# A change to a kernel

A Trainium2 kernel in Tile for eight cores. Each change is traced through the code before it is run; then its result is given, and at the end why.

## The inputs

From the reference program:

~~~python
D_MODEL = 1024
BATCH = 1
SEQ = 512
DEPTH = 2
N_META = 16
BLOCK_Q = 128
N_HEADS_SB = 8
N_HEADS_FOX = 8
HEAD_DIM = D_MODEL // (N_HEADS_SB + N_HEADS_FOX)
D_SB = N_HEADS_SB * HEAD_DIM
D_FOX = N_HEADS_FOX * HEAD_DIM
D_IN_ATTN = 3 * D_SB + 3 * D_FOX + N_HEADS_FOX
D_FF = 2816
POOL_WINDOWS = (2, 4, 8, 16)
N_POOL_GROUPS = len(POOL_WINDOWS)
POOL_GROUP = D_MODEL // N_POOL_GROUPS
RMS_EPS = 1e-6
N_EVEN = (DEPTH + 1) // 2
N_ODD = DEPTH // 2
kernel_name = "hybrid_stickbreak_fox_pool_macaron"
_drawn_inputs = setup_float32
def setup_float32(seed: int = 0) -> dict:
    key = jax.random.key(0)
    ks = jax.random.split(key, 20)
    f32 = jnp.float32
    nrm = lambda k, shp, s: jax.random.normal(k, shp, f32) * s
    return {
        "x": nrm(ks[0], (BATCH, SEQ, D_MODEL), 1.0),
        "meta_tokens": nrm(ks[1], (N_META, D_MODEL), 1.0),
        "g_ffn1": 1.0 + nrm(ks[2], (DEPTH, D_MODEL), 0.02),
        "w_ffn1_in": nrm(ks[3], (DEPTH, D_MODEL, 2 * D_FF), D_MODEL ** -0.5),
        "w_ffn1_out": nrm(ks[4], (DEPTH, D_FF, D_MODEL), D_FF ** -0.5),
        "g_mix": 1.0 + nrm(ks[5], (DEPTH, D_MODEL), 0.02),
        "g_ffn2": 1.0 + nrm(ks[6], (DEPTH, D_MODEL), 0.02),
        "w_ffn2_in": nrm(ks[7], (DEPTH, D_MODEL, 2 * D_FF), D_MODEL ** -0.5),
        "w_ffn2_out": nrm(ks[8], (DEPTH, D_FF, D_MODEL), D_FF ** -0.5),
        "w_attn_in": nrm(ks[9], (N_EVEN, D_MODEL, D_IN_ATTN), D_MODEL ** -0.5),
        "b_forget": 2.0 + nrm(ks[10], (N_EVEN, N_HEADS_FOX), 0.1),
        "w_attn_out": nrm(ks[11], (N_EVEN, D_SB + D_FOX, D_MODEL), (D_SB + D_FOX) ** -0.5),
        "w_pool": nrm(ks[12], (N_ODD, N_POOL_GROUPS, POOL_GROUP, POOL_GROUP), POOL_GROUP ** -0.5),
        "pool_scale": 1.0 + nrm(ks[13], (N_ODD, D_MODEL), 0.02),
        "g_final": 1.0 + nrm(ks[14], (D_MODEL,), 0.02),
    }
def setup_float32(seed=0):
    import zlib
    import numpy as np
    out = dict(_drawn_inputs(seed))
    spreads = {}
    factors = {'g_ffn1': 4.646,
     'g_mix': 3.177,
     'g_ffn2': 5.957,
     'b_forget': 49.592,
     'pool_scale': 18.685,
     'g_final': 8.22}
    for name, (base, spread) in spreads.items():
        noise = np.random.default_rng([zlib.crc32(name.encode()), seed]).standard_normal(out[name].shape)
        drawn = base * np.exp(spread * noise) if base else spread * noise
        out[name] = __import__('jax').numpy.asarray(drawn.astype(out[name].dtype))
    for name, factor in factors.items():
        out[name] = (out[name] * factor).astype(out[name].dtype)
    return out
def setup_inputs():
    return {k: jnp.asarray(v).astype(jnp.bfloat16) for k, v in setup_float32(0).items()}
~~~

## The kernel

This version passes the check below. Parts that the changes do not touch are left out, as marked.

~~~python
from concourse import mybir
import concourse.bass as bass
G8 = [list(range(8))]
ACT = mybir.ActivationFunctionType
ALU = mybir.AluOpType
AX = mybir.AxisListType
BF = mybir.dt.bfloat16
F32 = mybir.dt.float32
TH = 264
OWN = 33
HALO = 15
EXT = OWN + HALO
# ... lines 13 to 18 stand in the diff
        "w_ffn1_out": (None, c8, None),
        "w_ffn2_out": (None, c8, None),
    }
class K:
    def __init__(self, tc, ins, outs):
        self.tc, self.nc, self.ins, self.out = tc, tc.nc, ins, outs[0]
        self.alt = 0
    def pt(self, shape, dt, name, tag=None):
        if tag is None:
            return self.ph.tile(shape, dt, name=name)
        return self.ph.tile(shape, dt, name=name, tag=tag, bufs=2)
    def phase(self, name):
        return self.tc.tile_pool(name=name, bufs=1, reuse_waits="tile")
# ... lines 32 to 37 stand in the diff
        pool = self.psx if aux else self.psm
        return pool.tile([128, n], dt, name=name, tag="x" if aux else "m")
    def evac(self, out, in_, scale=None):
        nc = self.nc
        self.alt ^= 1
        if self.alt:
            if scale is None:
                nc.scalar.copy(out, in_)
            else:
                nc.scalar.activation(out, in_, ACT.Copy, scale=scale)
        else:
            if scale is None:
                nc.vector.tensor_copy(out, in_)
            else:
                nc.vector.tensor_scalar(out, in_, scale, None, ALU.mult)
    def consts(self):
        nc = self.nc
        self.ident = self.sb([128, 128], BF, "ident")
        self.identf = self.sb([128, 128], F32, "identf")
        self.ones = self.sb([128, 128], BF, "ones")
        self.onesf = self.sb([128, 128], F32, "onesf")
        self.mones = self.sb([128, 128], BF, "mones")
        self.mtri = self.sb([128, 128], BF, "mtri")
# ... lines 61 to 68 stand in the diff
        nc.vector.memset(zero[:], 0.0)
        nc.vector.memset(self.ones[:], 1.0)
        nc.vector.memset(self.mones[:], -1.0)
        def sel(out, in_, fill, mult, step, op, base=0):
            g.affine_select(out[:], in_[:], [[step, 128]], op, fill, base=base, channel_multiplier=mult)
        sel(self.ident, zero, 1.0, 1, -1, ALU.not_equal)
        sel(self.identf, zero, 1.0, 1, -1, ALU.not_equal)
        sel(self.mtri, self.mones, 0.0, 1, -1, ALU.is_ge)
        sel(self.trif, self.onesf, 0.0, -1, 1, ALU.is_ge)
        sel(self.nm_sb, zero, NEG, -1, 1, ALU.is_gt)
# ... lines 79 to 186 stand in the diff
        nc = self.nc
        n = min(128, FF - 128 * m)
        s = self.sb([128, TH], BF, f"s{key}{m}", tag="sil")
        if tanh:
            t = self.sb([128, TH], F32, f"t{key}{m}", tag="tnh")
            nc.scalar.activation(t[0:n], gp[0:n, 0:TH], ACT.Tanh, scale=0.5)
            nc.vector.scalar_tensor_tensor(s[0:n], t[0:n], 1.0, gp[0:n, 0:TH], ALU.add, ALU.mult)
# ... lines 194 to 266 stand in the diff
            (recv,) = cc.sems
# ... lines 268 to 302 stand in the diff
    def qkv(self, h, hn):
        nc, wa = self.nc, self.wa
        out = []
        for k in range(2):
            p = self.ps(f"qk{h}{k}")
            for c in range(8):
                nc.tensor.matmul(p[:, 0:TH], wa[:, c, 128 * k:128 * k + 128], hn[:, :, c, :], start=c == 0, stop=c == 7)
            t = self.pt([128, TH], BF, f"qkT{h}{k}")
            self.evac(t[:], p[:, 0:TH], 0.125 if k == 0 else None)
            out.append(t)
        hc = self.pt([128, 8, TH], BF, f"hc{h}")
        for lo, eng in ((0, nc.vector), (5, nc.gpsimd)):
            hi = 5 if lo == 0 else 8
            eng.tensor_copy(hc[:, lo:hi, :].rearrange("p c (r j) -> p c r j", j=OWN), hn[:, :, lo:hi, :].rearrange("p r c j -> p c r j"))
        v = self.pt([128, 3, 128], BF, f"v{h}")
        fl = self.pt([128, 3], F32, f"fl{h}")
        nc.vector.memset(fl[:], 0.0)
        for i, (a, b) in enumerate(CH):
            n = (b - a) * OWN
            p = self.ps(f"v{h}{i}")
            for c in range(8):
                nc.tensor.matmul(p[0:n, 0:129], hc[:, c, a * OWN:b * OWN], wa[:, c, 256:385], start=c == 0, stop=c == 7)
            self.evac(v[0:n, i, :], p[0:n, 0:128])
            nc.vector.tensor_scalar(fl[0:n, i:i + 1], p[0:n, 128:129], self.bf[0:n], None, ALU.add)
        self.qT[h], self.kT[h], self.v[h], self.fl[h] = out[0], out[1], v, fl
    def forget_act(self, h):
        nc = self.nc
        nl = self.pt([128, 3], F32, f"nl{h}")
        nc.scalar.activation(nl[:], self.fl[h][:], ACT.Softplus, scale=-1.0)
        nc.vector.tensor_tensor(nl[:], nl[:], self.valid[:], ALU.mult)
        self.nl[h] = nl
    def forget(self, h):
        nc = self.nc
        nl = self.nl[h]
        p = self.ps(f"fc{h}", aux=True)
        steps = [(self.trif, nl[0:99, 0:3], 0, 3), (self.onesf, nl[0:99, 0:2], 1, 3), (self.onesf, nl[0:99, 0:1], 2, 3)]
        if h:
            tot = self.pt([128, 3], F32, "totA")
            nc.vector.tensor_reduce(tot[:, 0:1], self.nl[0][:], AX.X, ALU.add)
            nc.vector.tensor_copy(tot[:, 1:2], tot[:, 0:1])
            nc.vector.tensor_copy(tot[:, 2:3], tot[:, 0:1])
            steps.append((self.onesf, tot[0:99, 0:3], 0, 3))
        for k, (l, r, a, b) in enumerate(steps):
            nc.tensor.matmul(p[0:99, a:b], l[0:99, 0:99], r, start=k == 0, stop=k == len(steps) - 1, skip_group_check=True)
        cc = self.pt([128, 3], F32, f"cc{h}")
        nc.vector.tensor_copy(cc[0:99], p[0:99, 0:3])
        pb = self.ps(f"fb{h}", aux=True)
        for i, (a, b) in enumerate(CH):
# ... lines 351 to 357 left out
    def attn(self, hq, hn):
# ... lines 359 to 373 left out
        for hk, i, s0, n in chunks:
            p, t0, W = zmm("z", hk, i, s0, n, True)
            sp = self.pt([128, TH], BF, f"sp{hq}{hk}{i}")
# ... lines 377 to 413 left out
        def fox2(i):
            _, t0, n, mx, pr = fx[i]
# ... lines 416 to 418 left out
            for hk in range(hq + 1):
                pp = self.ps(f"pp{hq}{i}{hk}")
                nk = i + 1 if hk == hq else 3
                for j in range(nk):
# ... lines 423 to 425 left out
                    nc.tensor.matmul(pp[0:n2, 100 * j:100 * j + n], pr[0:n, s0:s0 + n2], dg[0:n, 0:n], start=True, stop=True, skip_group_check=True)
                full = min(nk, 2)
                self.evac(pT[0:99, 3 * hk:3 * hk + full, t0:t0 + n], pp[0:99, 0:100 * full].rearrange("p (k j) -> p k j", j=100)[:, :, 0:n])
                if nk == 3:
                    self.evac(pT[0:66, 3 * hk + 2, t0:t0 + n], pp[0:66, 200:200 + n])
        yield
        fox1(0)
        stick2(0)
        yield
        fox1(1)
        stick2(1)
        yield
        fox1(2)
        stick2(2)
        yield
        for x in range(3, nch):
            stick2(x)
            fox2(x - 3)
            yield
        if nch == 3:
            for x in range(3):
                fox2(x)
            yield
        o = self.ps(f"osb{hq}", aux=True)
        for x, (hk, i, n, t0, a) in enumerate(av):
            nc.tensor.matmul(o[0:64, t0:TH], self.v[hk][0:n, i, 0:64], a[0:n, t0:TH], start=x == 0, stop=x == nch - 1, skip_group_check=True)
        nc.scalar.copy(self.oT[hq][0:64], o[0:64, 0:TH])
        o = self.ps(f"ofx{hq}", aux=True)
        ch = [(hk, i, (b - a) * OWN, a * OWN if hk == hq else 0) for hk in range(hq + 1) for i, (a, b) in enumerate(CH)]
        for x, (hk, i, n, t0) in enumerate(ch):
            nc.tensor.matmul(o[64:128, t0:TH], self.v[hk][0:n, i, 64:128], pT[0:n, 3 * hk + i, t0:TH], start=x == 0, stop=x == nch - 1, skip_group_check=True)
        nc.vector.tensor_copy(self.oT[hq][64:128], o[64:128, 0:TH])
    def o_exchange(self, h):
        nc = self.nc
        ob = self.sb([128, 8, OWN], BF, f"ob{h}")
        with self.tc.collective(replica_groups=G8, shared_outs=[ob[:]], sems=1) as cc:
            (recv,) = cc.sems
            inc = cc.remote_dma_broadcast_einops(ob[:], self.oT[h][:].rearrange("p (s j) -> p s j", j=OWN), remote_sem=recv, rearrange="R p S f -> S p R f")
            cc.wait_inc(recv, inc, acquire=[ob[:]])
        self.ob[h] = ob
    def oproj(self, h):
        nc = self.nc
        ob = self.ob[h]
        p = self.ps(f"op{h}")
        for f in range(8):
# ... lines 471 to 491 stand in the diff
            w = float(2 << g)
            for k in range(2):
                nc.vector.tensor_scalar(self.rc[0][:, 2 * g + k, :], t1[:], w, None, ALU.min)
            nc.vector.memset(self.rc[1][:, 2 * g:2 * g + 2, :], 1.0 / w)
# ... lines 496 to 526 stand in the diff
        s16 = self.pt([128, 2, EXT], F32, f"s16{h}", tag="s16")
        def add(o, i, sh):
            lo = 2 * sh - 1
            nc.vector.tensor_tensor(o[:, :, lo:EXT], i[:, :, lo:EXT], i[:, :, lo - sh:EXT - sh], ALU.add)
        add(s2, u[:], 1)
        add(s4, s2[:, 2:8], 2)
        add(s8, s4[:, 2:6], 4)
        add(s16, s8[:, 2:4], 8)
        pm = self.pt([128, 8, OWN], F32, f"pm{h}", tag="pm")
        for g, s in enumerate((s2, s4, s8, s16)):
            nc.vector.tensor_tensor(pm[:, 2 * g:2 * g + 2], s[:, 0:2, HALO:EXT], self.rc[h][:, 2 * g:2 * g + 2], ALU.mult)
        pb = self.pt([128, 8, OWN], BF, f"pb{h}", tag="pb")
        nc.vector.tensor_tensor(pb[:], pm[:], u[:, :, HALO:EXT], ALU.subtract)
        p = self.ps(f"py{h}")
        for c in range(8):
            g, mo = c // 2, c % 2
            for k in range(2):
                nc.tensor.matmul(p[:, OWN * c:OWN * c + OWN], self.wp[:, g, k, 128 * mo:128 * mo + 128], pb[:, 2 * g + k, :], start=k == 0, stop=k == 1)
# ... lines 545 to 554 stand in the diff
        ft = self.sb([OWN, 1024], BF, f"ft{h}")
        self.evac(ft[:], p[0:OWN, :])
        e = self.pt([OWN, 8, 1024], BF, f"fe{h}")
        with self.tc.collective(replica_groups=G8, shared_outs=[e[:]], sems=1) as cc:
            (recv,) = cc.sems
            inc = cc.remote_dma_broadcast_einops(e[:], ft[:], remote_sem=recv, repeat="R p f -> S p R f")
            cc.wait_inc(recv, inc, acquire=[e[:]])
        o = self.out[0]
        if h == 0:
            nc.sync.dma_start(out=o[0:17], in_=e[16:33, 0, :])
            nc.sync.dma_start(out=o[17:248].rearrange("(r j) d -> j r d", j=OWN), in_=e[:, 1:8, :])
# ... lines 566 to 588 stand in the diff
        hn = self.hn[h]
        return lambda c: hn[:, :, c, :]
    def run(self):
        nc, tc = self.nc, self.tc
        E = mybir.EngineType
# ... lines 594 to 677 stand in the diff
~~~

## The check

Each version is built for the chip and then run in the instruction-level simulator with its race detector on. The run must end, and the outputs must be finite and agree with the reference within bounds. A version can fail by a data race, a semaphore race, a deadlock, NaN or inf, wrong values, a read of memory that it has not written, or a refusal by the build. The simulator fills memory that was never written with NaN and refuses most reads of bytes that still belong to an earlier tile. Tile gives a tile its slot at its first write; tiles of one tag take their slots in the order in which the code first writes them, while other ready work may be reordered; a deadlock over slots is found when the kernel is built.

## Change 1, to the kernel above

~~~diff
--- before.py
+++ after.py
@@ -13,6 +13,8 @@
 FF = 352
 CH = [(0, 3), (3, 6), (6, 8)]
 NEG = -1.0e30
+EPS_HI = 134 / 2.0 ** 27
+EPS_LO = 1.0e-6 - EPS_HI
 def input_shard_spec():
     c8 = ("core_a", "core_b", "hbm")
     return {
@@ -32,6 +34,8 @@
     def sb(self, shape, dt, name, tag=None, bufs=None):
         if tag is None:
             return self.one.tile(shape, dt, name=name)
+        if shape[-1] in (EXT, 8 * HALO, TH + HALO):
+            return self.ph.tile(shape, dt, name=name, tag=tag, bufs=2)
         return self.rot.tile(shape, dt, name=name, tag=tag)
     def ps(self, name, dt=F32, aux=False):
         n = 512 if dt == F32 else 1024
@@ -61,8 +65,11 @@
         self.trif = self.sb([128, 128], F32, "trif")
         self.nm_sb = self.sb([128, 128], BF, "nm_sb")
         self.nm_fx = self.sb([128, 128], BF, "nm_fx")
-        self.mhalf = self.sb([128, EXT], F32, "mhalf")
-        nc.vector.memset(self.mhalf[:], -0.5)
+        self.oinv = self.sb([128, 128], BF, "oinv")
+        nc.vector.memset(self.oinv[:], 1.0 / 1024.0)
+        self.eps = self.sb([1, 2, EXT], BF, "eps")
+        nc.vector.memset(self.eps[:, 0, :], EPS_HI)
+        nc.vector.memset(self.eps[:, 1, :], EPS_LO)
         zero = self.sb([128, 128], F32, "zero")
         g = nc.gpsimd
         nc.vector.memset(self.onesf[:], 1.0)
@@ -79,108 +86,93 @@
         sel(self.nm_fx, zero, NEG, 1, -1, ALU.is_ge)
     def load_vectors(self):
         nc, ins = self.nc, self.ins
-        vt = self.sb([64, 128], BF, "vt")
-        vecs = [ins["g_ffn1"][0], ins["g_ffn1"][1], ins["g_mix"][0], ins["g_mix"][1],
-                ins["g_ffn2"][0], ins["g_ffn2"][1], ins["pool_scale"][0], ins["g_final"]]
-        names = ["f10", "f11", "m0", "m1", "f20", "f21", "ps", "fin"]
-        for i, v in enumerate(vecs):
-            eng = nc.gpsimd if i % 2 else nc.scalar
-            eng.dma_start(out=vt[8 * i:8 * i + 8, :], in_=v.rearrange("(c p) -> c p", p=128))
+        self.vt = vt = self.sb([64, 128], BF, "vt")
+        self.vnames = ["f10", "f11", "m0", "m1", "f20", "f21", "ps", "fin"]
+        for i, n in enumerate(("g_ffn1", "g_mix", "g_ffn2")):
+            nc.scalar.dma_start(out=vt[16 * i:16 * i + 16, :], in_=ins[n].rearrange("l (c p) -> (l c) p", p=128))
+        nc.scalar.dma_start(out=vt[48:56, :], in_=ins["pool_scale"][0].rearrange("(c p) -> c p", p=128))
+        nc.scalar.dma_start(out=vt[56:64, :], in_=ins["g_final"].rearrange("(c p) -> c p", p=128))
+    def vectors(self):
+        nc = self.nc
         pv = self.ps("pv", BF, aux=True)
-        nc.tensor.transpose(pv[:, 0:64], vt[:], self.ident[0:64, 0:64])
+        nc.tensor.transpose(pv[:, 0:64], self.vt[:], self.ident[0:64, 0:64])
         gv = self.sb([128, 64], F32, "gv")
         nc.vector.tensor_copy(gv[:], pv[:, 0:64])
-        self.g = {n: gv[:, 8 * i:8 * i + 8] for i, n in enumerate(names)}
-    def win_load(self, name, layer, tag, split=1):
-        nc = self.nc
-        w = self.wp2.tile([128, 8, 704], BF, name=tag, tag="wi")
-        src = self.ins[name][layer].rearrange("(c p) f -> p c f", p=128)
+        self.g = {n: gv[:, 8 * i:8 * i + 8] for i, n in enumerate(self.vnames)}
+    def win_load(self, name, layer, tag, split=8):
+        nc = self.nc
+        w = self.wp3.tile([128, 8, 704], BF, name=tag, tag="wi")
+        src = self.ins[name][layer].rearrange("(c p) (t f) -> p c t f", p=128, t=2)
         step = 8 // split
-        for s in range(split):
-            cs = slice(s * step, s * step + step)
-            nc.sync.dma_start(out=w[:, cs, 0:FF], in_=src[:, cs, bass.ds(self.pid * FF, FF)])
-            nc.sync.dma_start(out=w[:, cs, FF:704], in_=src[:, cs, bass.ds(self.pid * FF + 2816, FF)])
-        return w
+        out = []
+        def piece(c):
+            def go():
+                nc.sync.dma_start(out=w[:, c, :].rearrange("p (t f) -> p t f", t=2), in_=src[:, c, :, bass.ds(self.pid * FF, FF)])
+            return w[0:1, c, 0:1], go
+        return w, [piece(c) for c in range(8)]
     def wout_load(self, name, layer, tag):
         nc = self.nc
-        w = self.wp2.tile([128, 3, 1024], BF, name=tag, tag="wo")
+        w = self.wp3.tile([128, 3, 1024], BF, name=tag, tag="wo")
         src = self.ins[name][layer]
-        nc.sync.dma_start(out=w[:, 0:2, :], in_=src[0:256].rearrange("(c p) f -> p c f", p=128))
-        nc.sync.dma_start(out=w[0:96, 2, :], in_=src[256:352])
-        return w
+        def piece(m):
+            n = min(128, FF - 128 * m)
+            def go():
+                nc.sync.dma_start(out=w[0:n, m, :], in_=src[128 * m:128 * m + n])
+            return w[0:1, m, 0:1], go
+        return w, [piece(m) for m in range(3)]
+    def pump(self, n=1):
+        for _ in range(n):
+            if self.loads:
+                touch, go = self.loads.pop(0)
+                self.nc.vector.memset(touch, 0.0)
+                go()
     def start(self):
         nc, ins = self.nc, self.ins
         x, meta = ins["x"][0], ins["meta_tokens"]
-        self.xt = [self.pt([88, 1024], BF, f"xt{i}") for i in range(6)]
-        nc.sync.dma_start(out=self.xt[0][0:16, :], in_=meta[:, :])
-        nc.sync.dma_start(out=self.xt[0][16:88, :], in_=x[0:72])
-        for i in range(1, 3):
-            nc.sync.dma_start(out=self.xt[i][:], in_=x[88 * i - 16:88 * i + 72])
-    def start2(self):
-        nc, ins = self.nc, self.ins
-        x, meta = ins["x"][0], ins["meta_tokens"]
-        for i in range(3, 6):
-            nc.sync.dma_start(out=self.xt[i][:], in_=x[88 * i - 16:88 * i + 72])
-        hcat = self.dram.tile([TH, 1024], BF, name="hcat")
-        nc.gpsimd.dma_start(out=hcat[0:16], in_=meta[:, :])
-        nc.gpsimd.dma_start(out=hcat[16:TH], in_=x[0:248])
-        self.ow = [self.pt([OWN, 1024], BF, f"ow{h}") for h in range(2)]
-        nc.sync.dma_start(out=self.ow[1][:], in_=x[bass.ds(self.pid * OWN + 248, OWN)])
-        nc.sync.dma_start(out=self.ow[0][:], in_=hcat[bass.ds(self.pid * OWN, OWN)])
-    def first_norm(self, h):
-        nc = self.nc
-        hn = self.pt([128, 8, TH], BF, f"hn0_{h}")
-        xn = []
-        for i in range(3):
-            t = self.xt[3 * h + i]
-            junk = self.pt([88, 1024], BF, f"junk{i % 2}")
-            ss = self.pt([88, 1], F32, f"ss{h}{i}")
-            if i % 2 == 0:
-                nc.scalar.activation(junk[:], t[:], ACT.Square, accum_out=ss[:])
-            else:
-                nc.vector.scalar_tensor_tensor(junk[:], t[:], 1.0, t[:], ALU.mult, ALU.mult, accum_out=ss[:])
-            rs = self.pt([88, 1], F32, f"rs{h}{i}")
-            self.rstd_pow(rs[:], ss[:])
-            n = self.pt([88, 1024], BF, f"xn{h}{i}")
-            nc.vector.tensor_scalar(n[:], t[:], rs[:], None, ALU.mult)
-            xn.append(n)
-        self.hn0[h] = hn
+        self.own = [self.sb([49, 1024], BF, "ownA"), self.sb([OWN, 1024], BF, "ownB")]
+        e = self.own[0]
+        nc.scalar.dma_start(out=e[0:16], in_=meta[:, :])
+        nc.sync.dma_start(out=e[16:32], in_=x[bass.ds(((self.pid + 7) & 7) * OWN + 17, 16)])
+        nc.sync.dma_start(out=e[32:49], in_=x[bass.ds(self.pid * OWN, 17)])
+        nc.sync.dma_start(out=self.own[1][:], in_=x[bass.ds(self.pid * OWN + 248, OWN)])
+    def selector(self):
+        nc = self.nc
+        si = self.sb([49, OWN], mybir.dt.int32, "si")
+        nc.gpsimd.iota(si[:], [[-1, OWN]], base=0, channel_multiplier=1)
+        sf = self.sb([49, OWN], F32, "sf")
+        nc.vector.tensor_copy(sf[:], si[:])
+        pi = self.sb([128, 8], mybir.dt.int32, "pi")
+        nc.gpsimd.iota(pi[:], [[1, 8]], base=0, channel_multiplier=0)
+        pq = self.sb([128, 8], F32, "pq")
+        nc.vector.tensor_copy(pq[:], pi[:])
+        self.pf = self.sb([128, 1], F32, "pf")
+        nc.vector.tensor_copy(self.pf[:], pq[:, bass.ds(self.pidv, 1)])
+        off = self.sb([128, 1], F32, "off")
+        nc.vector.tensor_scalar(off[:], self.pf[:], 1.0, 16.0, ALU.min, ALU.mult)
+        self.sel = self.sb([49, OWN], BF, "sel")
+        nc.vector.tensor_scalar(self.sel[:], sf[:], off[0:49], None, ALU.is_equal)
+    def own_res(self, h):
+        nc = self.nc
+        r = self.sb([128, 8, EXT], F32, f"hres{h}")
+        p = self.ps(f"owp{h}", aux=True)
         for c in range(8):
-            p = self.ps(f"xtp{h}{c}", BF, aux=True)
-            for i in range(3):
-                nc.tensor.transpose(p[:, 88 * i:88 * i + 88], xn[i][:, 128 * c:128 * c + 128], self.ident[0:88, 0:88])
-            if c % 2:
-                nc.scalar.activation(hn[:, c, :], p[:, 0:TH], ACT.Copy, scale=self.g["f10"][:, c:c + 1])
-            else:
-                nc.vector.tensor_scalar(hn[:, c, :], p[:, 0:TH], self.g["f10"][:, c:c + 1], None, ALU.mult)
-    def own_res(self):
-        nc = self.nc
-        self.h = []
-        for h in range(2):
-            r = self.sb([128, 8, EXT], F32, f"hres{h}")
-            p = self.ps(f"owp{h}", BF, aux=True)
-            for c in range(8):
-                o = 34 * c
-                nc.tensor.transpose(p[:, o:o + OWN], self.ow[h][:, 128 * c:128 * c + 128], self.ident[0:OWN, 0:OWN])
-            nc.vector.tensor_copy(r[:, :, HALO:EXT], p[:, 0:272].rearrange("p (c j) -> p c j", j=34)[:, :, 0:OWN])
-            self.h.append(r)
-    def rstd_pow(self, out, in_):
-        nc = self.nc
-        nc.vector.tensor_scalar(out, in_, 1.0 / 1024.0, 1e-6, ALU.mult, ALU.add)
-        nc.gpsimd.tensor_tensor(out, out, self.mhalf[0:out.shape[0], 0:out.shape[1]], ALU.pow)
-    def rstd(self, key, n, in_):
+            s = self.sel[:] if h == 0 else self.ident[0:OWN, 0:OWN]
+            nc.tensor.matmul(p[:, OWN * c:OWN * c + OWN], self.own[h][:, 128 * c:128 * c + 128], s, start=True, stop=True)
+        nc.vector.tensor_copy(r[:, :, HALO:EXT], p[:, 0:TH].rearrange("p (c j) -> p c j", j=OWN))
+        self.h.append(r)
+    def warm(self, n):
+        p = self.ps("warm")
+        for _ in range(n):
+            self.nc.tensor.matmul(p[:, 0:512], self.ones[:], self.wz[:], start=True, stop=True)
+    def rstd(self, key, n, v):
         nc = self.nc
         I32 = mybir.dt.int32
-        v = self.sb([128, n], F32, f"rv{key}", tag=f"rv{n}")
-        i = self.sb([128, n], I32, f"ri{key}", tag=f"ri{n}")
         y = self.sb([128, n], F32, f"ry{key}", tag=f"ry{n}")
         t = self.sb([128, n], F32, f"rt{key}", tag=f"rt{n}")
-        nc.vector.tensor_scalar(v[:], in_, 1.0 / 1024.0, 1e-6, ALU.mult, ALU.add)
-        nc.vector.tensor_scalar(i[:], v[:].bitcast(I32), 1, None, ALU.logical_shift_right)
-        nc.vector.tensor_scalar(y[:].bitcast(I32), i[:], -1.0, float(0x5F3759DF), ALU.mult, ALU.add)
+        nc.vector.tensor_scalar(y[:].bitcast(I32), v.bitcast(I32), -0.5, float(0x5F3759DF), ALU.mult, ALU.add)
         for _ in range(2):
             nc.vector.scalar_tensor_tensor(t[:], y[:], -0.5, y[:], ALU.mult, ALU.mult)
-            nc.vector.tensor_tensor(t[:], t[:], v[:], ALU.mult)
+            nc.vector.tensor_tensor(t[:], t[:], v, ALU.mult)
             nc.vector.scalar_tensor_tensor(y[:], t[:], 1.5, y[:], ALU.add, ALU.mult)
         return y
     def glu(self, key, act, m, gp, up, tanh):
@@ -194,73 +186,79 @@
         else:
             nc.scalar.activation(s[0:n], gp[0:n, 0:TH], ACT.Silu)
         nc.vector.tensor_tensor(act[0:n, m, :], s[0:n], up[0:n, 0:TH], ALU.mult)
-    def ffn_first(self, key, hn, w, act):
-        nc = self.nc
-        ps = [(self.ps(f"g{key}{m}"), self.ps(f"u{key}{m}")) for m in range(3)]
-        for c in range(8):
-            for m in range(3):
-                n = min(128, FF - 128 * m)
-                for dst, off in zip(ps[m], (0, FF)):
+    def ffn(self, key, rhs, w, wo, ext=None, tanh=False):
+        nc = self.nc
+        lo = 0 if ext is None else HALO
+        act = self.sb([128, 3, TH + lo], BF, f"act{key}", tag=f"act{lo}")
+        if ext == 0:
+            nc.gpsimd.memset(act[:, :, 0:HALO], 0.0)
+        elif ext == 1:
+            nc.gpsimd.tensor_copy(act[0:96, :, 0:HALO], self.act0[0:96, :, TH:TH + HALO])
+            nc.gpsimd.tensor_copy(act[96:128, 0:2, 0:HALO], self.act0[96:128, 0:2, TH:TH + HALO])
+        self.act0 = act
+        for m in range(3):
+            n = min(128, FF - 128 * m)
+            gp, up = self.ps(f"g{key}{m}"), self.ps(f"u{key}{m}")
+            for dst, off in ((gp, 0), (up, FF)):
+                for c in range(8):
                     o = off + 128 * m
-                    nc.tensor.matmul(dst[0:n, 0:TH], w[:, c, o:o + n], hn[:, c, :], start=c == 0, stop=c == 7)
-        for m in range(3):
-            self.glu(key, act, m, ps[m][0], ps[m][1], False)
-    def ffn(self, key, rhs, w, wo, ext=None, tanh=False, first=None):
-        nc = self.nc
-        act = self.sb([128, 3, TH], BF, f"act{key}", tag="act")
-        if first is not None:
-            self.ffn_first(key, first, w, act)
+                    nc.tensor.matmul(dst[0:n, 0:TH], w[:, c, o:o + n], rhs(c), start=c == 0, stop=c == 7)
+                if off == 0:
+                    yield
+            self.glu(key, act[:, :, lo:TH + lo], m, gp, up, tanh)
             yield
-        else:
-            for m in range(3):
-                n = min(128, FF - 128 * m)
-                gp, up = self.ps(f"g{key}{m}"), self.ps(f"u{key}{m}")
-                for dst, off in ((gp, 0), (up, FF)):
-                    for c in range(8):
-                        o = off + 128 * m
-                        nc.tensor.matmul(dst[0:n, 0:TH], w[:, c, o:o + n], rhs(c), start=c == 0, stop=c == 7)
-                    if off == 0:
-                        yield
-                self.glu(key, act, m, gp, up, tanh)
-                yield
-        if ext is None:
-            P = self.sb([128, 8, 8, OWN], BF, f"P{key}", tag="P")
-            off = 0
-        else:
-            P = ext
-            off = HALO
-        self.P[key] = P
+        w_ = OWN + lo
+        self.P[key] = P = [self.sb([128, 8, 4, w_], BF, f"P{key}{k}", tag=f"P{k}{w_}") for k in range(2)]
         for f in range(8):
             op = self.ps(f"o{key}{f}")
             for m in range(3):
                 n = min(128, FF - 128 * m)
-                nc.tensor.matmul(op[:, 0:TH], wo[0:n, m, 128 * f:128 * f + 128], act[0:n, m, :], start=m == 0, stop=m == 2)
-            self.evac(P[:, :, f, off:off + OWN], op[:, 0:TH].rearrange("p (r j) -> p r j", j=OWN), 0.25 if tanh else 0.5)
+                nc.tensor.matmul(op[:, 0:TH + lo], wo[0:n, m, 128 * f:128 * f + 128], act[0:n, m, :], start=m == 0, stop=m == 2)
+            a = op[:, 0:TH + lo]
+            src = bass.AP(a.tensor, a.offset, [a.ap[0], [OWN, 8], [1, w_]])
+            self.evac(P[f // 4][:, :, f % 4, :], src, 0.25 if tanh else 0.5)
+            if f == 3:
+                self.Q[key] = [self.reduce(key + "0", P[0], w_)]
+            if f == 7:
+                self.Q[key].append(self.reduce(key + "1", P[1], w_))
             yield
     def reduce(self, key, P, n):
-        q = self.sb([128, 8 * n], BF, f"q{key}", tag=f"q{n}")
+        q = self.sb([128, 4 * n], BF, f"q{key}", tag=f"q{key[-1]}{n}")
         src = P[:].rearrange("p s c j -> p s (c j)")
         with self.tc.collective(replica_groups=G8, shared_outs=[q[:]], shared_ins=[P[:]], sems=1) as cc:
             (recv,) = cc.sems
             inc = cc.remote_dma_broadcast_einops(q[:], src, remote_sem=recv, reduce="R p S f -> S p f", op=ALU.add)
             cc.wait_inc(recv, inc, acquire=[q[:]], acquire_for_writing=[P[:]])
         return q[:].rearrange("p (c j) -> p c j", j=n)
-    def norm_rstd(self, key, h, lo):
+    def mean_start(self, key, n):
+        nc = self.nc
+        sp = self.ps(f"ssp{key}", aux=True)
+        for e in range(2):
+            nc.tensor.matmul(sp[:, 0:n], self.ones[0:1, :], self.eps[0:1, e, 0:n], start=e == 0, stop=False, skip_group_check=True)
+        return sp
+    def absorb(self, key, h, Q, g, lo):
         nc = self.nc
         n = EXT - lo
         sq = self.sb([128, 8, n], BF, f"sq{key}", tag=f"sq{n}")
-        nc.scalar.activation(sq[:], h[:, :, lo:EXT], ACT.Square)
-        sp = self.ps(f"ssp{key}", aux=True)
+        hg = self.sb([128, 8, n], F32, f"hg{key}", tag=f"hg{n}")
+        for k in range(2):
+            c = slice(4 * k, 4 * k + 4)
+            if Q is not None:
+                nc.vector.tensor_tensor(h[:, c, lo:EXT], h[:, c, lo:EXT], Q[k], ALU.add)
+            nc.scalar.activation(sq[:, c], h[:, c, lo:EXT], ACT.Square)
+        nc.vector.tensor_tensor(hg[:], h[:, :, lo:EXT], g.unsqueeze(2).to_broadcast([128, 8, n]), ALU.mult)
+        return sq, hg
+    def normed(self, key, sq, hg, out):
+        nc = self.nc
+        n = sq.shape[2]
+        sp = self.mean_start(key, n)
         for c in range(8):
-            nc.tensor.matmul(sp[:, 0:n], self.ones[:], sq[:, c, :], start=c == 0, stop=c == 7)
-        return self.rstd(key, n, sp[:, 0:n])
+            nc.tensor.matmul(sp[:, 0:n], self.oinv[:], sq[:, c, :], start=False, stop=c == 7, skip_group_check=True)
+        rs = self.rstd(key, n, sp[:, 0:n])
+        nc.vector.tensor_tensor(out, hg[:], rs[:].unsqueeze(1).to_broadcast([128, 8, n]), ALU.mult)
     def norm(self, key, h, g, lo, out):
-        nc = self.nc
-        n = EXT - lo
-        hg = self.sb([128, 8, n], F32, f"hg{key}", tag=f"hg{n}")
-        nc.vector.tensor_tensor(hg[:], h[:, :, lo:EXT], g.unsqueeze(2).to_broadcast([128, 8, n]), ALU.mult)
-        rs = self.norm_rstd(key, h, lo)
-        nc.vector.tensor_tensor(out, hg[:], rs[:].unsqueeze(1).to_broadcast([128, 8, n]), ALU.mult)
+        sq, hg = self.absorb(key, h, None, g, lo)
+        self.normed(key, sq, hg, out)
     def gather(self, key, mine, n, tag="hn"):
         e = self.sb([128, 8, n], BF, f"e{key}", tag=f"{tag}{n}")
         with self.tc.collective(replica_groups=G8, shared_outs=[e[:]], sems=1) as cc:
@@ -268,35 +266,49 @@
             inc = cc.remote_dma_broadcast_einops(e[:], mine, remote_sem=recv, repeat="R p f -> S p R f")
             cc.wait_inc(recv, inc, acquire=[e[:]])
         return e
-    def norm_gather(self, key, h, g, halo=False):
-        nc = self.nc
-        n = 8 * OWN + (8 * HALO if halo else 0)
-        mine = self.sb([128, n], BF, f"mine{key}", tag=f"mine{n}")
-        self.norm(key, h, g, HALO, mine[:, 0:8 * OWN].rearrange("p (c j) -> p c j", j=OWN))
+    def norm_gather(self, key, h, g, pre=None, halo=False):
+        nc = self.nc
+        n = 8 * OWN
+        sq, hg = pre or self.absorb(key, h, None, g, HALO)
+        mine = self.sb([128, n], BF, f"mine{key}", tag="mine")
+        self.normed(key, sq, hg, mine[:].rearrange("p (c j) -> p c j", j=OWN))
+        e = self.gather(key, mine[:], n)
         if halo:
-            nc.gpsimd.tensor_copy(mine[:, 8 * OWN:n].rearrange("p (c j) -> p c j", j=HALO), h[:, :, EXT - HALO:EXT])
-        e = self.gather(key, mine[:], n)
-        v = e[:, :, 0:8 * OWN].rearrange("p r (c j) -> p r c j", j=OWN)
-        return e, v
+            hm = self.sb([128, 8 * HALO], BF, f"hm{key}", tag="hm")
+            nc.vector.tensor_copy(hm[:].rearrange("p (c j) -> p c j", j=HALO), h[:, :, EXT - HALO:EXT])
+            self.es[key[-1]] = self.gather("h" + key, hm[:], 8 * HALO, tag="eh")
+        return e[:].rearrange("p r (c j) -> p r c j", j=OWN)
     def upd(self, h, q, lo):
         self.nc.vector.tensor_tensor(h[:, :, lo:EXT], h[:, :, lo:EXT], q, ALU.add)
     def attn_weights(self):
         nc = self.nc
         src = self.ins["w_attn_in"][0].rearrange("(c p) f -> p c f", p=128)
-        wa = self.sb([128, 8, 385], BF, "wa")
-        for k, b in enumerate((0, 1536, 512, 2048, 1024, 2560)):
-            nc.sync.dma_start(out=wa[:, :, 64 * k:64 * k + 64], in_=src[:, :, bass.ds(self.pid * 64 + b, 64)])
-        nc.sync.dma_start(out=wa[:, :, 384:385], in_=src[:, :, bass.ds(self.pid + 3072, 1)])
-        self.wa = wa
-        wo = self.sb([128, 8, 1024], BF, "wo")
+        self.wa = wa = self.sb([128, 8, 385], BF, "wa")
+        def piece(k, b, n, m):
+            def go():
+                nc.sync.dma_start(out=wa[:, :, k:k + n], in_=src[:, :, bass.ds(self.pid * m + b, n)])
+            return wa[0:1, 0, k:k + 1], go
+        out = [piece(64 * k, b, 64, 64) for k, b in enumerate((0, 1536, 512, 2048, 1024, 2560))]
+        out.append(piece(384, 3072, 1, 1))
+        return out
+    def attn_wo(self):
+        nc = self.nc
+        self.wo = wo = self.sb([128, 8, 1024], BF, "wo")
         so = self.ins["w_attn_out"][0]
-        nc.sync.dma_start(out=wo[0:64], in_=so[0:512].rearrange("(r p) f -> p r f", p=64))
-        nc.sync.dma_start(out=wo[64:128], in_=so[512:1024].rearrange("(r p) f -> p r f", p=64))
-        self.wo = wo
-        bfb = self.sb([128, 1], BF, "bfb")
-        nc.sync.dma_start(out=bfb[:], in_=self.ins["b_forget"][0:1, bass.ds(self.pid, 1)].to_broadcast([128, 1]))
+        def piece(k, r):
+            def go():
+                a = 512 * k + 64 * r
+                nc.sync.dma_start(out=wo[64 * k:64 * k + 64, r:r + 2], in_=so[a:a + 128].rearrange("(r p) f -> p r f", p=64))
+            return wo[64 * k:64 * k + 1, r, 0:1], go
+        return [piece(k, r) for k in range(2) for r in range(0, 8, 2)]
+    def attn_bias(self):
+        nc = self.nc
+        self.bfb = self.sb([128, 1], BF, "bfb")
+        nc.sync.dma_start(out=self.bfb[:], in_=self.ins["b_forget"][0:1, bass.ds(self.pid, 1)].to_broadcast([128, 1]))
+    def attn_setup(self):
+        nc = self.nc
         self.bf = self.sb([128, 1], F32, "bf")
-        nc.vector.tensor_copy(self.bf[:], bfb[:])
+        nc.vector.tensor_copy(self.bf[:], self.bfb[:])
         self.valid = self.sb([128, 3], F32, "valid")
         nc.vector.memset(self.valid[:], 1.0)
         nc.gpsimd.affine_select(self.valid[:, 2:3], self.valid[:, 2:3], [[0, 1]], ALU.is_gt, 0.0, base=66, channel_multiplier=-1)
@@ -471,21 +483,20 @@
             for r in range(8):
                 nc.tensor.matmul(p[:, OWN * f:OWN * f + OWN], self.wo[:, r, 128 * f:128 * f + 128], ob[:, r, :], start=r == 0, stop=r == 7)
         self.upd(self.h[h], p[:, 0:TH].rearrange("p (c j) -> p c j", j=OWN), HALO)
+    def pool_w(self):
+        nc = self.nc
+        self.wp = wp = self.sb([128, 4, 2, 256], BF, "wp")
+        def go():
+            nc.sync.dma_start(out=wp[:], in_=self.ins["w_pool"][0].rearrange("g (k p) d -> p g k d", p=128))
+        return [(wp[0:1, 0, 0, 0:1], go)]
     def pool_setup(self):
         nc = self.nc
-        wp = self.sb([128, 4, 2, 256], BF, "wp")
-        nc.sync.dma_start(out=wp[:], in_=self.ins["w_pool"][0].rearrange("g (k p) d -> p g k d", p=128))
-        self.wp = wp
         t1 = self.sb([128, OWN], F32, "t1")
         ti = self.sb([128, OWN], mybir.dt.int32, "ti")
         nc.gpsimd.iota(ti[:], [[1, OWN]], base=1, channel_multiplier=0)
         nc.vector.tensor_copy(t1[:], ti[:])
-        pf = self.sb([128, 1], F32, "pf")
-        pi = self.sb([128, 8], mybir.dt.int32, "pi")
-        nc.gpsimd.iota(pi[:], [[1, 8]], base=0, channel_multiplier=0)
-        pq = self.sb([128, 8], F32, "pq")
-        nc.vector.tensor_copy(pq[:], pi[:])
-        nc.vector.tensor_scalar(pf[:], pq[:, bass.ds(self.pidv, 1)], float(OWN), None, ALU.mult)
+        pf = self.sb([128, 1], F32, "pf33")
+        nc.vector.tensor_scalar(pf[:], self.pf[:], float(OWN), None, ALU.mult)
         nc.vector.tensor_scalar(t1[:], t1[:], pf[:], None, ALU.add)
         self.rc = [self.sb([128, 8, OWN], F32, f"rc{h}") for h in range(2)]
         for g in range(4):
@@ -496,31 +507,20 @@
         nc.vector.reciprocal(self.rc[0][:], self.rc[0][:])
     def pool_bufs(self):
         nc = self.nc
-        self.P2 = [self.pt([128, 8, 8, EXT], BF, f"P2_{h}") for h in range(2)]
         self.hz = self.pt([128, 2, 9, 8 * HALO], BF, "hz")
-        nc.vector.memset(self.P2[0][:, 0, :, 0:HALO], 0.0)
         nc.vector.memset(self.h[0][:, :, 0:HALO], 0.0)
+        nc.gpsimd.memset(self.hz[:, 0, 0, :], 0.0)
     def halo_res(self, h, e):
         nc = self.nc
-        n = 8 * OWN
         z = self.hz
-        if h == 0:
-            nc.gpsimd.memset(z[:, 0, 0, :], 0.0)
-        nc.gpsimd.tensor_copy(z[:, h, 1:9, :], e[:, :, n:n + 8 * HALO])
+        nc.gpsimd.tensor_copy(z[:, h, 1:9, :], e[:])
         if h == 0:
             nc.gpsimd.tensor_copy(z[:, 1, 0, :], z[:, 0, 8, :])
         nc.vector.tensor_copy(self.h[h][:, :, 0:HALO], z[:, h, bass.ds(self.pidv, 1), :].rearrange("p o (c j) -> p (o c) j", j=HALO))
-    def halo_part(self, h):
-        nc = self.nc
-        P = self.P2[h]
-        nc.gpsimd.tensor_copy(P[:, 1:8, 0:4, 0:HALO], P[:, 0:7, 0:4, OWN:EXT])
-        nc.vector.tensor_copy(P[:, 1:8, 4:8, 0:HALO], P[:, 0:7, 4:8, OWN:EXT])
-        if h == 0:
-            nc.gpsimd.tensor_copy(self.P2[1][:, 0, :, 0:HALO], P[:, 7, :, OWN:EXT])
-    def pool(self, h):
+    def pool(self, h, pre):
         nc = self.nc
         u = self.pt([128, 8, EXT], F32, f"u{h}", tag="u")
-        self.norm(f"pl{h}", self.h[h], self.g["m1"], 0, u[:])
+        self.normed(f"pl{h}", pre[0], pre[1], u[:])
         s2 = self.pt([128, 8, EXT], F32, f"s2{h}", tag="s2")
         s4 = self.pt([128, 6, EXT], F32, f"s4{h}", tag="s4")
         s8 = self.pt([128, 4, EXT], F32, f"s8{h}", tag="s8")
@@ -545,10 +545,10 @@
         y = self.pt([128, 8, OWN], F32, f"y{h}", tag="y")
         nc.vector.tensor_tensor(y[:], p[:, 0:TH].rearrange("p (c j) -> p c j", j=OWN), self.g["ps"].unsqueeze(2).to_broadcast([128, 8, OWN]), ALU.mult)
         self.upd(self.h[h], y[:], HALO)
-    def final(self, h):
+    def final(self, h, pre):
         nc = self.nc
         fo = self.sb([128, 8, OWN], BF, f"fo{h}")
-        self.norm(f"fin{h}", self.h[h], self.g["fin"], HALO, fo[:])
+        self.normed(f"fin{h}", pre[0], pre[1], fo[:])
         p = self.ps(f"fp{h}", BF, aux=True)
         for c in range(8):
             nc.tensor.transpose(p[0:OWN, 128 * c:128 * c + 128], fo[:, c, :], self.ident[:])
@@ -566,23 +566,22 @@
         else:
             nc.sync.dma_start(out=o[248:512].rearrange("(r j) d -> j r d", j=OWN), in_=e[:])
     def post(self, key, h, g, halo=False, ext=False):
+        lo = 0 if ext else HALO
+        pre = self.absorb(key, self.h[h], self.Q[key], self.g["m1" if ext else g], lo)
+        yield
         if ext:
-            self.halo_part(h)
-            q = self.reduce(key, self.P[key], EXT)
-        else:
-            q = self.reduce(key, self.P[key], OWN)
+            self.pool(h, pre)
+            yield
+            pre = None
+        self.hn[h] = self.norm_gather(g + key, self.h[h], self.g[g], pre=pre, halo=halo)
         yield
-        self.upd(self.h[h], q, 0 if ext else HALO)
-        if ext:
-            self.pool(h)
-        self.es[h], self.hn[h] = self.norm_gather(key, self.h[h], self.g[g], halo=halo)
-        yield
-    def weave(self, main, side, plan):
+    def weave(self, main, side, plan, pump={}):
         step = 0
         for _ in main:
             step += 1
             for _ in range(plan.get(step, 0)):
                 next(side, None)
+            self.pump(pump.get(step, 0))
         for _ in side:
             pass
     def rhs(self, h):
@@ -594,84 +593,83 @@
         self.pid = nc.sync.partition_id()
         self.pidv = nc.vector.partition_id()
         self.qT, self.kT, self.v, self.fl, self.nl, self.cb = {}, {}, {}, {}, {}, {}
-        self.hn0, self.hn, self.es, self.P, self.ob = {}, {}, {}, {}, {}
+        self.hn0, self.hn, self.es, self.P, self.Q, self.ob = {}, {}, {}, {}, {}, {}
         with tc.manual_schedule(engines={E.PE, E.SP, E.Activation, E.DVE, E.Pool}):
             self.body()
     def body(self):
         nc, tc = self.nc, self.tc
-        with self.phase("ph0") as self.ph:
-            self.start()
-            self.consts()
-            self.load_vectors()
-            w1i = self.win_load("w_ffn1_in", 0, "w1i", split=4)
-            self.start2()
-            w1o = self.wout_load("w_ffn1_out", 0, "w1o")
-            self.attn_weights()
-            w2i = self.win_load("w_ffn2_in", 0, "w2i")
-            w2o = self.wout_load("w_ffn2_out", 0, "w2o")
-            self.oT = [self.sb([128, TH], BF, f"oT{h}") for h in range(2)]
-            self.first_norm(0)
-            fa = self.ffn("a0", None, w1i, w1o, first=self.hn0[0])
-            next(fa)
-            self.first_norm(1)
-            for _ in fa:
-                pass
-            xa = self.post("a0", 0, "m0")
-            next(xa)
-            self.own_res()
-            self.pool_setup()
-            self.weave(self.ffn("a1", lambda c: self.hn0[1][:, c, :], w1i, w1o), xa, {5: 1})
-        w3i = self.win_load("w_ffn1_in", 1, "w3i")
-        w3o = self.wout_load("w_ffn1_out", 1, "w3o")
+        NP = {8: 1, 9: 1, 10: 1, 11: 1, 12: 1, 13: 1}
+        self.h = []
+        self.start()
+        w1i, p1i = self.win_load("w_ffn1_in", 0, "w1i")
+        for _, go in p1i:
+            go()
+        self.load_vectors()
+        self.consts()
+        self.selector()
+        self.attn_bias()
+        self.vectors()
+        w1o, p1o = self.wout_load("w_ffn1_out", 0, "w1o")
+        w2i, p2i = self.win_load("w_ffn2_in", 0, "w2i")
+        w2o, p2o = self.wout_load("w_ffn2_out", 0, "w2o")
+        w3i, p3i = self.win_load("w_ffn1_in", 1, "w3i")
+        w3o, p3o = self.wout_load("w_ffn1_out", 1, "w3o")
+        self.loads = p1o + self.attn_weights() + p2i + p2o + self.attn_wo() + p3i + p3o + self.pool_w()
+        self.oT = [self.sb([128, TH], BF, f"oT{h}") for h in range(2)]
+        self.own_res(0)
+        self.hn[0] = self.norm_gather("fa", self.h[0], self.g["f10"])
+        self.pump(3)
+        self.own_res(1)
+        self.hn[1] = self.norm_gather("fb", self.h[1], self.g["f10"])
+        self.weave(self.ffn("a0", self.rhs(0), w1i, w1o), iter(()), {}, {2: 2, 3: 1, 4: 1, 5: 1, 6: 1, 7: 1})
+        self.attn_setup()
+        xa = self.post("a0", 0, "m0")
+        self.weave(self.ffn("a1", self.rhs(1), w1i, w1o), xa, {4: 1, 5: 1}, NP)
+        w4i, p4i = self.win_load("w_ffn2_in", 1, "w4i")
+        w4o, p4o = self.wout_load("w_ffn2_out", 1, "w4o")
+        self.loads += p4i + p4o
         with self.phase("ph1") as self.ph:
             xb = self.post("a1", 1, "m0")
-            next(xb)
-            self.weave(self.attn(0, self.hn[0]), xb, {3: 1})
+            self.weave(self.attn(0, self.hn[0]), xb, {2: 1, 3: 1}, {3: 2, 4: 2, 5: 2})
             self.o_exchange(0)
+            self.pool_setup()
             at = self.attn(1, self.hn[1])
             next(at)
             next(at)
+            self.pump(4)
             self.oproj(0)
-            _, self.hn[0] = self.norm_gather("b0", self.h[0], self.g["f20"])
+            self.hn[0] = self.norm_gather("b0", self.h[0], self.g["f20"])
             next(at)
             next(at)
-            self.weave(self.ffn("c0", self.rhs(0), w2i, w2o, tanh=True), at, {1: 1, 2: 1, 3: 1, 4: 1, 5: 1, 6: 2})
+            self.weave(self.ffn("c0", self.rhs(0), w2i, w2o, tanh=True), at, {1: 1, 2: 1, 3: 1, 4: 1, 5: 1, 6: 2}, NP)
             self.o_exchange(1)
         with self.phase("ph2") as self.ph:
             self.pool_bufs()
             xa = self.post("c0", 0, "f11", halo=True)
-            next(xa)
             self.oproj(1)
-            _, self.hn[1] = self.norm_gather("b1", self.h[1], self.g["f20"])
-            self.weave(self.ffn("c1", self.rhs(1), w2i, w2o), xa, {1: 1})
-            self.halo_res(0, self.es[0])
-            w4i = self.win_load("w_ffn2_in", 1, "w4i")
-            w4o = self.wout_load("w_ffn2_out", 1, "w4o")
+            self.hn[1] = self.norm_gather("b1", self.h[1], self.g["f20"])
+            self.weave(self.ffn("c1", self.rhs(1), w2i, w2o), xa, {1: 1, 2: 1}, NP)
+            self.halo_res(0, self.es["0"])
             xb = self.post("c1", 1, "f11", halo=True)
-            next(xb)
-            self.weave(self.ffn("d0", self.rhs(0), w3i, w3o, ext=self.P2[0]), xb, {5: 1})
-            self.halo_res(1, self.es[1])
+            self.weave(self.ffn("d0", self.rhs(0), w3i, w3o, ext=0), xb, {4: 1, 5: 1}, NP)
+            self.halo_res(1, self.es["1"])
             xa = self.post("d0", 0, "f21", ext=True)
-            next(xa)
-            self.weave(self.ffn("d1", self.rhs(1), w3i, w3o, ext=self.P2[1]), xa, {5: 1})
+            self.weave(self.ffn("d1", self.rhs(1), w3i, w3o, ext=1), xa, {4: 1, 5: 1, 9: 1}, NP)
             xb = self.post("d1", 1, "f21", ext=True)
-            next(xb)
-            self.weave(self.ffn("e0", self.rhs(0), w4i, w4o), xb, {5: 1})
+            self.weave(self.ffn("e0", self.rhs(0), w4i, w4o), xb, {4: 1, 5: 1, 9: 1}, NP)
         with self.phase("ph3") as self.ph:
-            q = self.reduce("e0", self.P["e0"], OWN)
             step = 0
             for _ in self.ffn("e1", self.rhs(1), w4i, w4o):
                 step += 1
+                if step == 4:
+                    pre = self.absorb("e0", self.h[0], self.Q["e0"], self.g["fin"], HALO)
                 if step == 5:
-                    self.upd(self.h[0], q, HALO)
-                    self.final(0)
-            q = self.reduce("e1", self.P["e1"], OWN)
-            self.upd(self.h[1], q, HALO)
-            self.final(1)
+                    self.final(0, pre)
+            pre = self.absorb("e1", self.h[1], self.Q["e1"], self.g["fin"], HALO)
+            self.final(1, pre)
 def kernel(tc, ins, outs):
     k = K(tc, ins, outs)
     with tc.sbuf_pool(name="one", bufs=1) as k.one, tc.sbuf_pool(name="rot", bufs=2) as k.rot, \
-            tc.sbuf_pool(name="wp2", bufs=2) as k.wp2, \
-            tc.tile_pool(name="dram", bufs=1, space=bass.MemoryType.DRAM) as k.dram, \
+            tc.sbuf_pool(name="wp3", bufs=3) as k.wp3, \
             tc.psum_pool(name="psm", bufs=6) as k.psm, tc.psum_pool(name="psx", bufs=2) as k.psx:
         k.run()
~~~

### Trace

1. The hunks in order.
 - Constants: EPS_HI and EPS_LO are added.
 - `sb`: tagged tiles whose last dim is 48, 120 or 279 go to `self.ph` with two slots.
 - `consts`: `mhalf` goes; `oinv` and `eps` [1,2,48] come.
 - Loaders: `load_vectors` is split. `win_load`, `wout_load`, `attn_weights`, `attn_wo` and `pool_w` return pieces, and `pump` issues them, except those of `w1i`, which `body` issues itself. Pool `wp3` has 3 slots for tags `wi` and `wo`.
 - Start: `ownA` [49,1024], `ownB`, `sel`, and `own_res` by matmul.
 - `rstd`, `mean_start`, `absorb`, `normed`: epsilon and mean are formed in PSUM.
 - `ffn`: halo columns inside `act`, P in two halves, reduces at f == 3 and f == 7.
 - `norm_gather`: the halo has its own gather. `halo_part` goes.
 - `post`, `weave` and `body`: new step plans and pump counts.

2. Constants and mean. The `eps` matmuls have K=1: `ones[0:1, :]` against `eps[0:1, e, 0:n]`, both memset in `consts`. The first has start=True and the seven-plus-one `oinv` matmuls have start=False, so they accumulate on bits the first one set over the same n columns. 1/1024 is exact in bf16. In `rstd` the only PSUM tensor input of each instruction is `v`, which satisfies the one-PSUM-input rule of the Trainium skill's PSUM page. The multiply by -0.5 and add of 0x5F3759DF runs in fp32 and gives only a seed; two Newton steps follow. Closed.

3. `sb` routing. Before `ph1` no phase is open. Is a 48, 120 or 279 tile tagged there? `sq33`, `hg33`, `ry33`, `mine` (264), `hn264`, `act0` (264) and `P033` all miss the tuple. `act15`, `P048`, `sq48`, `hm` and `eh120` first appear in ph2. Closed.

4. `ffn` with halo. For d0, `gpsimd.memset(act[:, :, 0:HALO], 0.0)` fills columns 0..14 and glu writes 15..278. For d1 columns 0..14 come from `act0[.., 264:279]`, which are tokens 249..263 of half A. Partitions 96..127 are copied only for m = 0, 1, and m = 2 uses only 96 rows. The evacuation reads [33, 8], [1, 48]: the last run begins at 231 and ends at 279, equal to TH + lo. Rank r gets tokens 33r-15..33r+32. Closed by those counts.

5. Slots of `hn264`, two of them: fa 0, fb 1, m0a0 0, m0a1 1, b0 0, b1 1, f11c0 0, f11c1 1, f21d0 0, f21d1 1. m0a0 is gathered at step 5 of a1, when a0 has read fa in full. f11c1 is gathered inside d0, after c1 has read b1. f21d1 is gathered inside e0, after d1 has read f11c1. No tile waits on a later reader.

6. Halo. `hz[:, 0, 0, :]` is zeroed in `pool_bufs`, positions 1..8 are filled by `e[:]` of [128,8,120], and `es` is keyed by "0" and "1" through `key[-1]`. `halo_res(0)` precedes post d0, and `halo_res(1)` precedes post d1. `absorb` with lo = 0 then adds 48-wide Q. Closed.

7. `ownA` and `sel`. Does each core pick its own 33 tokens? Rows 0..15 are meta, rows 16..31 are x[((pid+7)&7)*33+17 ..+16], rows 32..48 are x[pid*33 ..+17]. `si` is i - j, and `off` is min(pid,1)*16.
 - Core 1: off 16, j = 0 picks row 16 = x[17], and token 33 is x[17]. j = 16 picks row 32 = x[33]; correct. Core 7 is alike.
 - Core 0: off 0, so j picks row j. j = 0..15 give meta, correct. j = 16 picks row 16 = x[7*33+17] = x[248], while token 16 is x[0]. j = 32 picks row 32 = x[0], while token 32 is x[16].
 So core 0 has 17 wrong tokens in half A. They are finite, and they reach the residual and the gather. The output `o[0:17] = e[16:33, 0, :]` is built from exactly these. This is a wrong-values fault on every schedule.

8. Pieces and pumps: is each weight loaded before its reader is issued? `self.loads = p1o + attn_weights + p2i + p2o + attn_wo + p3i + p3o + pool_w`. Cumulative ends: 3, 10 (six slices and one column), 18, 21, 29 (k in 0,1 and r in 0,2,4,6), 37, 40, 41.
 - `self.pump(3)`: 3, so w1o is complete before a0.
 - a0 plan `{2: 2, 3: 1, 4: 1, 5: 1, 6: 1, 7: 1}`: 7, total 10, so wa is complete before attn(0).
 - a1 with NP, steps 8..13 of its 14: 6, total 16.
 - attn(0) plan `{3: 2, 4: 2, 5: 2}`: at most 6, total 22. The printed attn yields give at least five steps for nch == 3, and extra unseen yields add nothing, since the plan names only 3, 4, 5.
 - `self.pump(4)`: total 26.
 - Then `self.oproj(0)`.
 `attn_wo` ends at piece 29. Pieces 22..25 are k = 0, and piece 26 is k = 1, r = 0. Pieces 27..29, namely `wo[64:128, 2:8]`, are still in the list.

9. Can something else write them first? `wo` is an untagged tile of pool `one`, made in `attn_wo`; the only writers are the memset of `touch` and `go()`, both in `pump`. `weave` calls `self.pump(pump.get(step, 0))` and the body has no other call before `oproj(0)`. The omitted attn lines are unchanged, and `pump` did not exist before this change, so they cannot call it. Dependency tracking cannot help, since the DMAs are traced later, as writes after the read.

10. What `oproj(0)` reads: `for r in range(8)` with `self.wo[:, r, 128 * f:128 * f + 128]` on all 128 partitions. At r = 2, f = 0 it reads partitions 64..127 that nothing has written. Pool `one` spans the kernel and `wo` has its own bytes there, so they hold NaN fill rather than an older tile. The matmul also would carry NaN into `h[0]`. The read itself is the fault, on every core and schedule.

11. Remaining pumps. c0 needs pieces up to 21, and 26 are issued. c0 NP takes the total to 32, c1 NP to 38, and d0 reads w3i (ends 37), which holds; w3o ends at 40 and is first read at f = 0, step 7's work, while NP begins after step 8. So piece 39 onward of w3o is also late: `wo[0:n, 1, ..]` for d0 is read unwritten. This is a second instance of the same fault, met later. `warm` names `self.wz`, which is never made, but `warm` is not called.

12. Weighing. Step 7 gives wrong finite values, visible only when outputs are compared. Step 10 is met during the run, before any output, and is certain. NaN is its consequence, so a report might name NaN instead. The forecast is that `oproj(0)` reads `wo[64:128, 2:8]` before anything has written it.

Verdict before the run: it reads memory that it has not written, or goes out of bounds (chance of passing: 2 in 100).

### Result

The version read memory that it had not written, or went out of bounds.

~~~text
concourse.bass_interp.WorkerFailure: Worker process crashed during simulation: 1 (exit code 1), 5 (exit code 1)
Worker 1 raised RuntimeError: Attempt to read data for sbuf tensor wo_195 (id: 37) accessed memory that's partially uninitialized
(The other workers' errors are in this exception's `raised`, and on stderr.)
~~~

## Trying a fix

Steps 8 and 10 already hold this fault: worker 1's `wo_195` is the tile of `attn_wo`, partly unwritten because 26 of the 29 pieces needed are issued before `oproj(0)`. Three more there also bring `w3o` and `w4o` in time. Step 7's wrong rows on core 0 are mended in `sel`.

~~~diff
--- before.py
+++ after.py
@@ -151,5 +151,6 @@
         nc.vector.tensor_scalar(off[:], self.pf[:], 1.0, 16.0, ALU.min, ALU.mult)
         self.sel = self.sb([49, OWN], BF, "sel")
-        nc.vector.tensor_scalar(self.sel[:], sf[:], off[0:49], None, ALU.is_equal)
+        nc.vector.tensor_scalar(self.sel[:, 0:16], sf[:, 0:16], off[0:49], None, ALU.is_equal)
+        nc.vector.tensor_scalar(self.sel[:, 16:OWN], sf[:, 16:OWN], 16.0, None, ALU.is_equal)
     def own_res(self, h):
         nc = self.nc
@@ -637,5 +638,5 @@
             next(at)
             next(at)
-            self.pump(4)
+            self.pump(7)
             self.oproj(0)
             self.hn[0] = self.norm_gather("b0", self.h[0], self.g["f20"])
~~~

Totals become 29 before `oproj(0)`, 35 after c0, 41 after c1, 47 after d0 and 52 after d1, so every weight is issued before its reader. On core 0, columns 16 to 32 of `sel` now take rows 32 to 48, which are x[0] to x[16]; other cores keep their selection. No tile is added. The remaining risk is a race or a value fault in the later exchanges, which the run never reached. Chance of passing: 75 in 100.

The patched version passed the check.

The run confirms that the patched version gets through every reader and agrees with the reference; it was not run on a chip. The unwritten read is cured by issuing the pieces earlier, with no check loosened and the list with its step plan kept. Three more pieces are queued together ahead of `oproj(0)`. No run tested the `sel` hunk alone. `warm` still names `self.wz`, which is never made; it would need mending before any call.

## Why change 1 failed

The deciding rule is how Tile tracks dependencies: a read traced before its load has no writer to wait for, and Tile then orders the later load behind that read. Before the change, `attn_weights` traced both `wo` DMAs in `ph0`, ahead of every reader.

For the second fault, step 7's, the rule is that a one-hot matmul copies whichever row its offset names, so finite wrong rows raise no report. The old row lookup in `hcat` held on every core.

On a chip the matmul would take whatever those SBUF bytes held and put it into the residual: harm, by the code, not run.

The trace in hindsight. The forecast before the first run was right. Step 8 decided it by its count, with steps 9 and 10 closing on the reader. Steps 8 and 9 lean on left-out attn lines, but soundly: the plan names only steps 3 to 5, which the printed yields reach, and those lines predate `pump`. The result settles that the report is an unwritten read rather than NaN; the printed text names only workers 1 and 5, so "every core" rests on the code.

Step 7's second fault is real in the code, though no run showed it alone: with off = 0, core 0 picks x[248] at j = 16. The patched version lacks it, since columns 16 to 32 of `sel` take the row 16 further on every core. Step 11's late `w3o` is also gone: 41 pieces are issued before d0, against the 40 needed. Step 11 left out `w4o`, which ends at piece 52: with the first plan only 50 are issued before e0, and NP there pumps only from step 8, after the first read at f = 0.

To carry over. When weight loads move into a list drained by a step plan, add up the pieces issued before each first reader and compare with the index of that weight's last piece. Where a selection offset is special on one core, work out that core's rows in every source group.
